# A change to a kernel

A Trainium2 kernel in Tile. Each change is traced through the code before it is run; then its result is given, and at the end why.

## The inputs

From the reference program:

~~~python
D_MODEL = 1024
BATCH = 1
SEQ = 2048
DEPTH = 1
HEAD_DIM = 64
D_MIX = D_MODEL
D_CONV = D_MIX // 2
D_ATTN = D_MIX - D_CONV
N_HEADS = D_ATTN // HEAD_DIM
CONV_WIDTH = 3
DILATED_BRANCHES = ((128, 1), (512, 4), (2048, 16))
BLOCK = 128
D_FF = ((-(-8 * D_MODEL // 3) + 255) // 256) * 256
D_IN = 3 * D_CONV + 3 * D_ATTN
EPS = 1e-6
kernel_name = "hybrid_shortconv_dilated_swa_swiglu"
_drawn_inputs = setup_inputs
def setup_inputs(seed: int = 0) -> dict:
    key = jax.random.key(seed)
    ks = jax.random.split(key, 13)
    f32 = jnp.float32
    def gain(k_, n):
        return 1.0 + 0.05 * jax.random.normal(k_, (DEPTH, n), f32)
    return {
        "x": jax.random.normal(ks[0], (BATCH, SEQ, D_MODEL), f32),
        "g_mix": gain(ks[1], D_MODEL),
        "w_in": jax.random.normal(ks[2], (DEPTH, D_MODEL, D_IN), f32) * D_MODEL ** -0.5,
        "conv_w": jax.random.normal(ks[3], (DEPTH, CONV_WIDTH, D_CONV), f32) * CONV_WIDTH ** -0.5,
        "g_q": gain(ks[4], HEAD_DIM),
        "g_k": gain(ks[5], HEAD_DIM),
        "g_conv_out": gain(ks[6], D_CONV),
        "g_attn_out": gain(ks[7], D_ATTN),
        "w_out": jax.random.normal(ks[8], (DEPTH, D_MIX, D_MODEL), f32) * D_MIX ** -0.5,
        "g_ffn": gain(ks[9], D_MODEL),
        "w_gate": jax.random.normal(ks[10], (DEPTH, D_MODEL, D_FF), f32) * D_MODEL ** -0.5,
        "w_up": jax.random.normal(ks[11], (DEPTH, D_MODEL, D_FF), f32) * D_MODEL ** -0.5,
        "w_down": jax.random.normal(ks[12], (DEPTH, D_FF, D_MODEL), f32) * D_FF ** -0.5,
    }
def setup_inputs(seed=0):
    import zlib
    import numpy as np
    out = dict(_drawn_inputs(seed))
    spreads = {}
    factors = {}
    for name, (base, spread) in spreads.items():
        noise = np.random.default_rng([zlib.crc32(name.encode()), seed]).standard_normal(out[name].shape)
        drawn = base * np.exp(spread * noise) if base else spread * noise
        out[name] = __import__('jax').numpy.asarray(drawn.astype(out[name].dtype))
    for name, factor in factors.items():
        out[name] = (out[name] * factor).astype(out[name].dtype)
    return out
~~~

## The kernel

This version passes the check below. Parts that the changes do not touch are left out, as marked.

~~~python
from contextlib import ExitStack, nullcontext
from itertools import chain, islice
import math
import concourse.bass as bass
import concourse.tile as tile
from concourse import mybir
from concourse.masks import make_identity
F32 = mybir.dt.float32
F16 = mybir.dt.float16
I32 = mybir.dt.int32
AF = mybir.ActivationFunctionType
ALU = mybir.AluOpType
AX = mybir.AxisListType
PSUM = bass.MemoryType.PSUM
DRAM = bass.MemoryType.DRAM
P = 128
S = 2048
D = 1024
KC = D // P
NT = S // P
# ... lines 21 to 23 left out
HD = 64
EPS = 1e-6
class Builder:
# ... lines 27 to 87 left out
    def gains(self, pool, parts, tag, shift):
# ... lines 89 to 91 left out
        for ap in parts:
            n = ap.shape[0] // P
# ... lines 94 to 98 left out
    def weights(self, cols, ux, dst=None, raw=None):
        nc = self.nc
        C = sum(ap.shape[1] for ap in cols)
# ... lines 102 to 104 left out
        for ap in cols:
            n = ap.shape[1]
# ... lines 107 to 116 left out
        sg = self.wsm.tile([P, KC], F32, name="w_sg")
        nc.vector.tensor_scalar_mul(sg, self.g_in[0], s)
        for k in range(KC):
            nc.scalar.activation(wh[:, k], raw[:, k], AF.Copy, scale=sg[:, k:k + 1])
            nc.vector.scalar_tensor_tensor(wl[:, k], raw[:, k], sg[:, k:k + 1], wh[:, k], op0=ALU.mult, op1=ALU.subtract)
# ... lines 122 to 127 left out
    def spill_pair(self, cols, ux, dst, un):
        nc = self.nc
        raws = []
        for ap in cols:
            raw = self.wraw.tile([P, KC, 256], F32, name="wraw")
            nc.sync.dma_start(raw, ap.rearrange("(c p) n -> p c n", p=P))
            raws.append(raw)
        s, u = self.pow2(self.wsm, self.vmax(*(r.rearrange("p k c -> p (k c)") for r in raws)), "w", 13, 13)
        nc.vector.tensor_tensor(un, u, ux, op=ALU.mult)
        sg = self.wsm.tile([P, 4], F32, name="w_sg")
        nc.vector.tensor_scalar(sg, self.g_out[0][:, 4:8], s, 2.0 ** -9, op0=ALU.mult, op1=ALU.mult)
        for i, raw in enumerate(raws):
            wh = self.wsp.tile([P, KC, 256], F16, name="wh")
            wl = self.wsp.tile([P, KC, 256], F16, name="wl")
            for k, f in [(slice(0, 4), s)] + [(4 + k, sg[:, k:k + 1]) for k in range(4)]:
# ... lines 143 to 150 left out
        mm = self.nc.tensor.matmul
        for k in ks:
            self.pe = mm(ps, lhsT=lh(k), rhs=rh(k), start=k == ks[0], stop=False)
            mm(ps, lhsT=lh(k), rhs=rl(k), start=False, stop=False)
            mm(ps, lhsT=ll(k), rhs=rh(k), start=False, stop=k == ks[-1])
            yield
    def transpose(self, out, in_):
        return self.nc.sync.dma_start_transpose(out=out, in_=in_)
    def run(self):
        tc, nc, A = self.tc, self.nc, self.A
        with ExitStack() as ctx:
            cp = ctx.enter_context(tc.tile_pool(name="const", bufs=1))
            self.cp = cp
            dr = self.dr = ctx.enter_context(tc.tile_pool(name="dram", bufs=1, space=DRAM))
            self.d_ya = dr.tile([P, 4, S], F32, name="d_ya")
            self.d_v = [dr.tile([2, S, 2 * HD + 2], F16, name=f"d_v{g}") for g in range(4)]
            self.d_u = [[dr.tile([S, self.W], F32, name=f"d_u{h}_{b}") for b in range(2)] for h in range(H)]
            self.d_wo = [dr.tile([P, 2, KC, 512], F16, name=f"d_wo{g}") for g in range(2)]
            self.d_y = dr.tile([S, 512], F32, name="d_y")
            self.d_x1 = dr.tile([S, D], F32, name="d_x1")
            self.d_h = dr.tile([S // 2, 7, 2 * 512], F16, name="d_h")
            self.d_wd = [dr.tile([P, NF // 2, 2, 512], F16, name=f"d_wd{n}") for n in range(7)]
            self.d_a = dr.tile([P, NF, S], F32, name="d_a")
# ... lines 174 to 180 stand in the diff
            self.wq = ctx.enter_context(tc.tile_pool(name="wq", bufs=2))
            with ExitStack() as c1:
                e = c1.enter_context
                self.psmm = e(tc.tile_pool(name="psmm", bufs=3, space=PSUM))
                self.qk = e(tc.tile_pool(name="qk", bufs=2))
                self.mixer(c1)
                self.fs = ctx.enter_context(tc.tile_pool(name="fs", bufs=1, side="right"))
                self.fw = ctx.enter_context(tc.tile_pool(name="fw", bufs=15, side="right"))
                self.gs = ctx.enter_context(tc.tile_pool(name="gs", bufs=2, side="right"))
                self.psg = ctx.enter_context(tc.tile_pool(name="psg", bufs=4, space=PSUM, side="right"))
                self.out_b()
            self.ffn()
        self.otherwise()
    def setup(self):
        nc, A, cp = self.nc, self.A, self.cp
        self.g_in = self.gains(cp, [A["g_mix"][0]], "gin", 0)
        make_identity(nc, self.ident32)
        nc.vector.memset(self.ones, 1.0)
        for i, b in enumerate(self.SHIFTS):
            nc.vector.memset(self.eps[:, i:i + 1], 4.0 ** -b * EPS)
        nc.scalar.square(self.ones, self.ones)
        self.yamax = cp.tile([P, 16], F32, name="yamax")
        self.ssa = cp.tile([P, NT], F32, name="ssa")
        self.uq = cp.tile([P, 5], F32, name="uq")
        self.uo = self.uoa = cp.tile([P, 2], F32, name="uo")
        self.ga = cp.tile([P, 2, 4], F32, name="ga")
        self.rau = cp.tile([P, 2, NT], F32, name="rau")
        self.wc = cp.tile([P, 4, 3], F32, name="convw")
        for t in range(3):
            nc.scalar.dma_start(self.wc[:, :, t], A["conv_w"][0, t].rearrange("(c p) -> p c", p=P))
    def norm(self, i, xt, hl):
# ... lines 212 to 214 left out
        for j in range(n):
            nc.sync.dma_start(xt[j], self.A["x"][0][(i + j) * P:(i + j + 1) * P])
            nc.scalar.activation(hl[j][:, 0], xt[j], AF.Square, accum_out=ss[:, j:j + 1])
        r = self.rnorm(self.nxs, ss, n, D, f"nx{n}", self.XS)
        for j in range(n):
            h, l = hl[j][:, 0], hl[j][:, 1]
# ... lines 221 to 223 left out
            for q in range(2):
                self.sp = self.transpose(self.x[c][q][:, :, t], hl[j][:, q])
    def conv_steps(self, j, W, before=None, scratch=None):
# ... lines 227 to 234 left out
        for c in range(S // NC):
# ... lines 236 to 250 left out
            w1 = own[:, 0:2] if own is not None else pair(c, "qT").rearrange("p (a b) -> p a b", a=2)
# ... lines 252 to 262 left out
            else:
                nc.scalar.copy(cu[:, 0:2], prev[:, NC:NC + 2])
# ... lines 265 to 301 left out
    def conv_end(self, g):
        nc, cp = self.nc, self.cp
        o = slice(8 * g, 8 * g + 8)
        s, u = self.pow2(cp, self.vmax(self.yamax[:, o]), f"ya{g}", 13 - 9, 13 - 9)
        nc.vector.tensor_scalar_mul(self.ga[:, g], self.g_out[0][:, 0:4], s)
        v = cp.tile([P, 8], F32, name=f"cv_v{g}")
        nc.vector.tensor_scalar(v, self.ssa[:, o], 1.0 / 512, EPS, op0=ALU.mult, op1=ALU.add)
        r = self.rsqrt(cp, v, 8, f"cvr{g}")
        for m in range(2):
            nc.vector.tensor_scalar(self.rau[:, m, o], r, u, self.uoa[:, m:m + 1], op0=ALU.mult, op1=ALU.mult)
    def mixer(self, ctx):
# ... lines 313 to 316 left out
        with tc.tile_pool(name="keep", bufs=1) as self.keep:
            self.in_and_conv()
            self.attention()
    def in_and_conv(self):
        tc, nc, A = self.tc, self.nc, self.A
        w_in, w_out = A["w_in"][0], A["w_out"][0]
        self.d_wq = [self.dr.tile([P, 2, KC, 384], F16, name=f"d_wq{g}") for g in range(5)]
        with ExitStack() as c:
# ... lines 325 to 327 left out
            xp = self.xp = e(tc.tile_pool(name="nx", bufs=6))
# ... lines 329 to 334 left out
            ux = self.cp.tile([P, 1], F32, name="ux")
# ... lines 336 to 344 left out
            def norm(i, n):
                two = self.qk.tile([P, 2, D], F32, name="qT") if i <= 6 < i + n else None
# ... lines 347 to 350 left out
            for m in range(4):
                spills.append(lambda m=m: self.spill([w_in[:, o + m * P:o + (m + 1) * P] for o in (1536, 2048, 2560)], ux,
                                                     self.d_wq[m], self.uq[:, m:m + 1]))
            spills.append(lambda: self.spill(cols(3), ux, self.d_wq[4], self.uq[:, 4:5]))
            for m in range(2):
                spills.append(lambda m=m: self.spill_pair([w_out[:, 256 * q:256 * (q + 1)] for q in (2 * m, 2 * m + 1)],
                                                          self.g_out[1], self.d_wo[m], self.uo[:, m:m + 1]))
            for j in range(3):
# ... lines 359 to 372 left out
                if j == 1:
                    self.g_out = self.gains(self.cp, [A["g_conv_out"][0], A["g_attn_out"][0]], "gout", 9)
                n = -1
                for step in self.conv_steps(j, W, before):
# ... lines 377 to 379 left out
                    if j < 2 and n == (6, 2)[j]:
                        t1 = self.wq.tile([P, 2, KC, 384], F16, name="wq")
                        with tc.issue_after(self.dve.ins), tc.issue_after(self.sp.ins):
                            u1 = self.weights(cols(j + 1), ux, dst=(t1[:, 0], t1[:, 1]))[2]
                    elif n in ((9, 11), (5, 8, 11), (3, 8))[j]:
                        with tc.issue_after(self.sp.ins):
# ... lines 386 to 392 left out
    def attention(self):
        tc = self.tc
        with ExitStack() as c:
# ... lines 396 to 398 left out
            self.up = e(tc.tile_pool(name="up", bufs=1))
            self.at = e(tc.tile_pool(name="at", bufs=1))
            self.pools(e)
            self.attention_pairs()
    def attention_pairs(self):
# ... lines 404 to 427 left out
        sts = [dict() for _ in range(4)]
        for n, _ in enumerate(self.qkv_steps(0, sts[0])):
# ... lines 430 to 432 left out
        for g in range(4):
            a = self.attn_steps(g, sts[g])
            p = self.qkv_steps(g + 1, sts[g + 1]) if g < 3 else tail
# ... lines 436 to 439 left out
            for n, _ in enumerate(a):
                marks.append(self.pe_av.ins)
# ... lines 442 to 447 left out
    def tail_steps(self):
        nc, cp = self.nc, self.cp
# ... lines 450 to 476 left out
    def out_a(self, p):
# ... lines 478 to 484 left out
        xk = self.qk.tile([P, 2, D], F32, name="kb" if p % 2 else "qT")
# ... lines 486 to 492 left out
        for j in range(2):
# ... lines 494 to 506 left out
            self.x1[p].append(x1)
    def out_b(self):
        tc, nc, A = self.tc, self.nc, self.A
        with ExitStack() as c:
            e = c.enter_context
            op = self.op = e(tc.tile_pool(name="op", bufs=1))
            self.g_ffn = self.gains(self.cp, [A["g_ffn"][0]], "gffn", 0)
            self.u_ffn = self.cp.tile([P, 1], F32, name="u_ffn")
# ... lines 515 to 517 left out
            def prep(p):
# ... lines 519 to 521 left out
                for j in range(2):
                    tt = slice((p + 8 * j) * P, (p + 8 * j + 1) * P)
                    nc.sync.dma_start(yb[:, j, 0:512 - HD], self.d_y[tt, 0:512 - HD])
                ss = self.wsm.tile([P, 2, 2], F32, name="op_ss")
                hl = yh[:, p % 2]
# ... lines 527 to 529 left out
                for q, cs in enumerate((slice(0, cut), slice(cut, 512)) if p < 1 else (slice(0, 512),)):
                    for j in range(2):
                        nc.scalar.activation(hl[:, j, 0, cs], yb[:, j, cs], AF.Square, accum_out=ss[:, q, j:j + 1])
# ... lines 533 to 536 left out
                for j in range(2):
                    nc.scalar.activation(hl[:, j, 0], yb[:, j], AF.Copy, scale=r[:, j:j + 1])
                    nc.vector.scalar_tensor_tensor(hl[:, j, 1], yb[:, j], r[:, j:j + 1], hl[:, j, 0], op0=ALU.mult,
                                                   op1=ALU.subtract)
                    self.sp = self.transpose(mt[:, :, :, j].rearrange("p q k t -> p (q k) t"), hl[:, j].rearrange("p q c -> p (q c)"))
                return mt
            def tiles(p, mt):
# ... lines 544 to 547 left out
                for j in range(2):
# ... lines 549 to 558 left out
                    xs.append(xn)
# ... lines 560 to 568 left out
                for src, q, n in ((xs[0].rearrange("p (a b) -> p a b", a=2), 0, 2), (b22.unsqueeze(1), 2, 1),
                                  (t[:, 0:2], 3, 2), (t[:, 2:4], 5, 2)):
                    o = op.tile([P, n, 2, 512], F16, name=f"hl{q}", bufs=2 if n < 2 else 1)
                    nc.scalar.copy(o[:, :, 0], src)
# ... lines 573 to 577 left out
            for p in range(8):
                nx = prep(p + 1) if p < 7 else None
# ... lines 580 to 582 left out
                for n in {5: (0, 5), 6: (4, 1)}.get(p, ()):
                    with tc.issue_after(self.sp.ins):
                        self.ffn_load(self.big, n, 0, self.TAG[n])
                tiles(p, mt)
                mt = nx
                if p in (3, 5):
                    with tc.issue_after(self.dve.ins), tc.issue_after(self.act.ins), tc.issue_after(self.sp.ins):
                        self.Wn.append(self.left(A[("w_gate", "w_up")[len(self.Wn)]][0], 0))
# ... lines 591 to 598 left out
    def wsplit(self, x, s=None):
        w = self.fw.tile([P, 2, 4, P], F16, name="w")
        if s is None:
            self.nc.scalar.copy(w[:, 0], x)
# ... lines 603 to 607 left out
    def left(self, w, f):
# ... lines 609 to 616 left out
        sg = self.wsm.tile([P, KC], F32, name="w_sg")
        nc.vector.tensor_scalar_mul(sg, self.g_ffn[0], s)
        for k in range(KC):
            nc.scalar.activation(raw[:, k], raw[:, k], AF.Copy, scale=sg[:, k:k + 1])
# ... lines 621 to 655 left out
    def ffn(self):
# ... lines 657 to 659 left out
        with ExitStack() as c:
# ... lines 661 to 663 left out
            fp = e(tc.tile_pool(name="fd", bufs=1))
            amax = fp.tile([P, NP, 8], F32, name="amax")
            self.wpow = fp.tile([P, NP], F32, name="wpow")
            with ExitStack() as c2:
# ... lines 668 to 689 left out
                for f in range(NP):
                    W = Wn
                    for cc in range(2):
# ... lines 693 to 705 left out
                        sg = {}
                        def fin(x, ij, src):
                            if x == 0:
                                t = gp.tile([P, 512], F32, name="sg", bufs=4)
                                nc.scalar.activation(t, src, AF.Silu, scale=ug)
                                sg[ij] = t
                            else:
                                a = gp.tile([P, 512], F32, name="a", bufs=3)
                                nc.vector.scalar_tensor_tensor(a, src, uu, sg[ij], op0=ALU.mult, op1=ALU.mult)
# ... lines 715 to 718 left out
                        for x, (Wx, ps) in enumerate(((Wg, pg), (Wu, pu))):
# ... lines 720 to 725 left out
                            s1c = nc.scalar.copy(s1[x], ps[0])
# ... lines 727 to 742 left out
            with ExitStack() as c2:
# ... lines 744 to 746 left out
                sp = fp
# ... lines 748 to 750 left out
                def load_set(b):
                    f0, f1 = sets[b]
                    n_f = f1 - f0
                    m = sp.tile([P, 4], F32, name="am")
                    nc.vector.tensor_reduce(m[:, 0:n_f], amax[:, f0:f1], axis=AX.X, op=ALU.max)
                    nc.vector.tensor_tensor(m[:, 0:n_f], m[:, 0:n_f], self.wpow[:, f0:f1], op=ALU.mult)
                    s, u = self.pow2(sp, self.vmax(m[:, 0:n_f]), f"a{b}", 12, 24)
                    sf = sp.tile([P, 4], F32, name=f"asf{b}")
# ... lines 759 to 764 left out
                def fetch(b, p):
# ... lines 766 to 768 left out
                    for i in range(2):
                        for h in range(2):
                            self.sp = nc.sync.dma_start(raw[:, 0:n_f, 2 * i + h],
                                              self.d_a[:, f0 + NP * h:f1 + NP * h, (p + 8 * i) * P:(p + 8 * i + 1) * P])
                    return raw
                def prep(b, p, sf, raw):
# ... lines 775 to 783 left out
                    L = [None] * 7
                    for n in self.ORDER:
                        L[n] = self.fw.tile([P, 2, 4, P], F16, name="w")
                        nc.scalar.copy(L[n][:, 0, 0:n_f], src[n])
# ... lines 788 to 833 left out
                st = load_set(0)
                L = prep(0, 0, st[0], fetch(0, 0))
                second = fetch(0, 1)
                sp_ = self.sp
                for i in range(NT):
                    t = xp.tile([P, D], F32, name=f"x1_{i}")
                    x1.append(t)
# ... lines 841 to 844 left out
                for n, (b, p) in enumerate(work):
                    nx = []
                    def ahead():
                        if n + 1 < len(work):
                            b1, p1 = work[n + 1]
                            st1 = load_set(b1) if b1 != b else st
                            nx.extend((prep(b1, p1, st1[0], fetch(b1, p1) if n else second), st1))
                    if n:
                        ahead()
                    run(b, p, L, st[2], st[1], None if n else ahead)
                    if nx:
                        L, st = nx
class Fast(Builder):
    XS = 8
    RATE = 1.95
    def check(self):
        nc = self.nc
        nc.vector.tensor_single_scalar(self.dmin, self.dmin, 2.0 ** -6, op=ALU.is_lt)
        nc.vector.tensor_copy(self.low, self.vmax(self.dmin))
    def otherwise(self):
        rv = self.nc.values_load(self.low[0:1].bitcast(I32), min_val=0, max_val=0x3F800000,
                                 skip_runtime_bounds_check_because="it is 0.0 or 1.0")
        with self.tc.If(rv > 0):
            General(self.tc, self.A).run()
    def in_and_conv(self):
# ... lines 870 to 875 stand in the diff
            self.tmp = e(tc.tile_pool(name="tmp", bufs=3))
            self.cvx = e(tc.tile_pool(name="cvx", bufs=4, space=PSUM))
            self.pstr = e(tc.tile_pool(name="pstr", bufs=1, space=PSUM))
            early, norms = ExitStack(), ExitStack()
            self.cs = early.enter_context(tc.tile_pool(name="cs", bufs=2))
            xp = norms.enter_context(tc.tile_pool(name="nx", bufs=6, side="right"))
            self.nxs = norms.enter_context(tc.tile_pool(name="nxs", bufs=3, side="right"))
            self.setup()
            self.uoa = cp.tile([P, 2], F32, name="uoa")
            self.uc = cp.tile([P, 3], F32, name="uc")
            self.sv = cp.tile([P, 4], F32, name="sv")
            ux = self.ux = cp.tile([P, 1], F32, name="ux")
            nc.vector.tensor_scalar_mul(ux, self.g_in[1], 2.0 ** -self.XS)
            raw0 = self.wq.tile([P, 3, KC, P], F32, name="wq")
            t0 = self.wq.tile([P, 2, KC, 384], F16, name="wq")
            W = [None] * 3
            def first(m):
                cs = slice(m * P, (m + 1) * P)
                W[m] = self.weights([w_in[:, 512 * m:512 * m + P]], ux, dst=(t0[:, 0, :, cs], t0[:, 1, :, cs]),
                                    raw=raw0[:, m])
            def norm(i, n):
                two = self.qk.tile([P, 2, D], F32, name="qT") if i <= 6 < i + n else None
                self.norm(i, [two[:, k - 6] if k in (6, 7) else xp.tile([P, D], F32, name="nx_x") for k in range(i, i + n)],
# ... lines 899 to 914 left out
            for step in self.conv_steps(0, W, before):
# ... lines 916 to 918 left out
                if n == 6:
# ... lines 920 to 923 left out
                    with tc.issue_after(self.dve.ins), tc.issue_after(self.sp.ins):
# ... lines 925 to 930 left out
            for g in range(4):
                Wg = Wn
                for i in range(4):
                    with ExitStack() as behind:
# ... lines 935 to 938 left out
                        if (g, i) == (0, 2):
                            self.g_out = self.gains(cp, [A["g_conv_out"][0], A["g_attn_out"][0]], "gout", 9)
# ... lines 941 to 945 left out
    def operands(self, g):
# ... lines 947 to 956 left out
        sg = self.wsm.tile([P, KC], F32, name="w_sg")
        nc.vector.tensor_scalar_mul(sg, self.g_in[0], s)
        for k in range(KC):
            nc.scalar.activation(raw[:, k], raw[:, k], AF.Copy, scale=sg[:, k:k + 1])
# ... lines 961 to 963 left out
        def split(n, src):
            W[n] = self.ring.tile([P, 2, 4, 192], F16, name="w")
            hi, lo = (W[n][:, q].rearrange("p k (a d) -> p k a d", a=3) for q in range(2))
            nc.scalar.copy(hi, src)
# ... lines 968 to 971 left out
    def qk_constants(self):
        nc, A, kp = self.nc, self.A, self.keep
# ... lines 974 to 993 left out
    def project(self, g, c, W):
# ... lines 995 to 1033 left out
                      nc.vector.scalar_tensor_tensor(vl, fv, sv, vh, op0=ALU.mult, op1=ALU.subtract).ins]
        rows = slice(512 * c, 512 * (c + 1))
        for h in range(2):
            nc.sync.dma_start(self.d_v[g][h, rows].rearrange("(t p) c -> p t c", p=P),
                              vs[:, h].rearrange("p t x d -> p t (x d)"))
        ss, r, t = (fq.tile([P, 16], F32, name=nm) for nm in ("qk_ss", "qkr_y", "qkr_t"))
        nc.vector.tensor_reduce(ss, nv.rearrange("p x b d -> p (x b) d"), axis=AX.X, op=ALU.add)
        nc.scalar.activation(t, ss, AF.Ln, scale=1.0 / HD, bias=self.lnb[:, 0:1])
        nc.scalar.activation(r, t, AF.Exp, scale=-0.5, bias=self.lnb[:, 1:2])
        nc.vector.tensor_scalar(ss, ss, 1.0 / HD, EPS, op0=ALU.mult, op1=ALU.add)
        nc.vector.scalar_tensor_tensor(t, r, -0.5 * 2.0 ** -22, r, op0=ALU.mult, op1=ALU.mult)
        nc.vector.tensor_tensor(t, t, ss, op=ALU.mult)
        nc.vector.scalar_tensor_tensor(r, t, 1.5, r, op0=ALU.add, op1=ALU.mult)
        p = nc.gpsimd
        p.tensor_tensor(nv, fi[:, :, 0:128].rearrange("p x (b d) -> p x b d", b=2),
                        r.rearrange("p (x b) -> p x b", b=2).unsqueeze(3).broadcast_to([P, 8, 2, HD]), op=ALU.mult)
        nk = nv[:, :, 1]
        hl = self.qkhl
        self.marks.append(p.tensor_tensor(nk, nk, self.kgain.unsqueeze(1).broadcast_to([P, 8, HD]), op=ALU.mult).ins)
        for h in range(2):
            q, k = n[:, h, :, 0], n[:, h, :, 1]
            nc.scalar.copy(hl[:, :, h, 0], q)
            nc.scalar.copy(hl[:, :, 2 + h], k.unsqueeze(2).broadcast_to([P, 4, 2, HD]))
            p.tensor_tensor(hl[:, :, h, 1], q, hl[:, :, h, 0], op=ALU.subtract)
# ... lines 1058 to 1063 stand in the diff
        for m in range(3):
            o = 512 * m + (j + 1) * P
            nc.sync.dma_start(raw[:, :, m * P:(m + 1) * P], w_in[:, o:o + P].rearrange("(c p) n -> p c n", p=P))
        s, u = self.pow2(self.wsm, self.vmax(raw.rearrange("p k c -> p (k c)")), "w", 13, 13)
        nc.vector.tensor_tensor(self.uc[:, j:j + 1], u, self.ux, op=ALU.mult)
        sg = self.wsm.tile([P, KC], F32, name="w_sg")
        nc.vector.tensor_scalar_mul(sg, self.g_in[0], s)
        for k in range(KC):
            nc.scalar.activation(raw[:, k], raw[:, k], AF.Copy, scale=sg[:, k:k + 1])
        for m in range(3):
            w = self.tmp.tile([P, 2, KC, P], F16, name="t4")
            src = raw[:, :, m * P:(m + 1) * P]
            nc.scalar.copy(w[:, 0], src)
            nc.gpsimd.tensor_tensor(w[:, 1], src, w[:, 0], op=ALU.subtract)
            nc.sync.dma_start(self.d_wc[j][:, m], w)
    def spill_out(self, half, m):
        nc, w_out = self.nc, self.A["w_out"][0]
        raws = []
        for q in range(2):
            raw = self.tmp.tile([P, 4, 256], F32, name="t4")
            nc.sync.dma_start(raw, w_out[512 * half:512 * (half + 1), 512 * m + 256 * q:512 * m + 256 * (q + 1)]
                              .rearrange("(c p) n -> p c n", p=P))
            raws.append(raw)
        s, u = self.pow2(self.wsm, self.vmax(*(r.rearrange("p k c -> p (k c)") for r in raws)), "w", 13, 13)
        nc.vector.tensor_tensor((self.uoa, self.uo)[half][:, m:m + 1], u, self.g_out[1], op=ALU.mult)
        if half:
            sg = self.wsm.tile([P, 4], F32, name="w_sg")
            nc.vector.tensor_scalar(sg, self.g_out[0][:, 4:8], s, 2.0 ** -9, op0=ALU.mult, op1=ALU.mult)
            parts = [(k, sg[:, k:k + 1]) for k in range(4)]
        else:
            parts = [(slice(0, 4), s)]
        for q, raw in enumerate(raws):
# ... lines 1096 to 1098 left out
            nc.scalar.copy(w[:, 0], raw)
# ... lines 1100 to 1102 left out
    def conv_steps(self, j, W, before=None):
        nc, wc = self.nc, self.wc
        prev = late = None
        for c in range(4):
# ... lines 1107 to 1131 left out
            else:
                nc.scalar.copy(cu[:, 0:2], prev[:, 512:514])
            prev = cu
            nc.vector.scalar_tensor_tensor(cu[:, 2:514], ups, u, y, op0=ALU.mult, op1=ALU.mult)
            nc.scalar.activation(y, cu[:, 2:514], AF.Copy, scale=wc[:, j, 2:3])
            nc.vector.scalar_tensor_tensor(y, cu[:, 1:513], wc[:, j, 1:2], y, op0=ALU.mult, op1=ALU.add)
            nc.vector.scalar_tensor_tensor(y, cu[:, 0:512], wc[:, j, 0:1], y, op0=ALU.mult, op1=ALU.add)
            yield True
            gb, u = yield from gemm(1)
            self.dve = nc.vector.scalar_tensor_tensor(y, gb, u, y, op0=ALU.mult, op1=ALU.mult)
            nc.sync.dma_start(self.d_ya[:, j, t], y)
            at = c % 2 * 8 + 2 * j + c // 2
            nc.vector.tensor_reduce(self.yamax[:, at:at + 1], y, axis=AX.X, op=ALU.max,
                                    apply_absolute_value=True)
            s2 = self.sq[c] if j == 1 else self.cs.tile([P, 512], F32, name="c2", bufs=2)
            nc.scalar.activation(s2, y, AF.Square)
            if j > 1:
                nc.gpsimd.tensor_tensor(self.sq[c], self.sq[c], s2, op=ALU.add)
                s2 = self.sq[c]
            yield True
            late = s2 if j in (0, 3) else None
        self.last = late
    def load_pair(self, g, st):
        nc = self.nc
        for i, (nm, x) in enumerate((("qT", "qT"), ("ka", "ka"), ("kb", "kl"))):
            st[x] = self.qk.tile([P, 2, S], F16, name=nm, bufs=2)
# ... lines 1158 to 1169 stand in the diff
        t = self.vp.tile([P, NT, 2 * HD + 2], F16, name="v", bufs=2)
        if b == 1:
            for n in (0, 2):
                nc.sync.dma_start(t.rearrange("p (n r) c -> p n (r c)", n=4)[:, n:n + 2],
                                  dv.rearrange("(n p r) c -> p n (r c)", n=4, r=4)[:, n:n + 2])
        elif b == 2:
            nc.sync.dma_start(t.rearrange("p r c -> p (r c)"), dv.rearrange("(p r) c -> p (r c)", r=16))
        else:
            nc.sync.dma_start(t, dv.rearrange("(n p) c -> p n c", p=P))
        return t
    def attn_steps(self, g, st, nx):
        nc = self.nc
        uv = self.at.tile([P, 1], F32, name="uv")
        nc.vector.tensor_scalar_mul(uv, self.uq[:, g:g + 1], 2.0 ** 17)
# ... lines 1184 to 1196 stand in the diff
                ts = slice(c, c + n)
                bm = self.at.tile([P, NT], F32, name="bm", bufs=2)[:, 0:n]
                X = [r[:, ts] for r in (U[h, 0], R[h, 1], R[h, 2])]
# ... lines 1200 to 1206 stand in the diff
                nc.vector.tensor_scalar_mul(bm, bm, uv)
                y = self.y7[:, ts] if last else X[0][:, :, 0:HD]
# ... lines 1209 to 1215 stand in the diff
                    return q[:, u * P:(u + n) * P]
                if b == 1:
                    return q16.rearrange("p (x j) (n a) -> p j n x a", j=4, n=4)[:, u % 4, u // 4:u // 4 + n]
                return q16[:, u]
            def keys(u):
                o, d = ((u * P, 1), (u // 4 * 512 + u % 4, 4), (u, 16))[b]
                return [k[:, o:o + (P - 1) * d + 1:d] for k in (ka, kl)]
            step = 4 if b == 1 else 1
            if b == 1:
                tiles = [[4 * n + j for j in (j0, j0 + 1) for n in (n0, n0 + 1)] for n0 in (0, 2) for j0 in (0, 2)]
            else:
                tiles = [list(range(u0, u0 + 4)) for u0 in ((0, 8, 4, 12) if last and b == 0 else range(0, NT, 4))]
            for us in tiles:
                av = self.psav.tile([P, 4, HD + 1], F32, name="av")
                for pr in ((us,) if b == 2 else (us[0:2], us[2:4])):
                    if b == 2:
                        runs = [(u, u, 1) for u in pr]
                    else:
                        u, w = pr
                        runs = [(u, u, 2), (w, w, 1)]
                        if u >= step:
                            runs.insert(0, (u - step, u, 1))
                    at, o = {}, 0
                    sp = self.pss.tile([P, 512], F32, name="s")
                    for kb_, u, n in runs:
                        for i, k in enumerate(keys(kb_)):
                            nc.tensor.matmul(sp[:, o:o + n * P], lhsT=k, rhs=queries(u, n), start=i == 0, stop=i == 1)
# ... lines 1243 to 1255 stand in the diff
                    for u in pr:
                        ops = [(et[:, x, at[kb_, u]], Vb[:, kb_, c:c + HD + 1]) for x, c in ((0, 0), (0, HD + 1), (1, 0))
                               for kb_ in (u - step, u) if (kb_, u) in at]
                        for n_, (p_, v_) in enumerate(ops):
                            self.pe_av = nc.tensor.matmul(av[:, us.index(u)], lhsT=p_, rhs=v_, start=n_ == 0,
# ... lines 1261 to 1270 stand in the diff
                du = self.d_u[2 * g + h][b - 1]
                if b == 1:
                    for x in range(4):
                        nc.sync.dma_start(du.rearrange("(n a x r) c -> x a n (r c)", n=4, x=4, r=4)[x],
                                          Ub.rearrange("p (n r) c -> p n (r c)", n=4)[32 * x:32 * x + 32])
                else:
                    nc.sync.dma_start(du.rearrange("(p r) c -> p (r c)", r=16), Ub.rearrange("p r c -> p (r c)"))
# ... lines 1278 to 1284 stand in the diff
        self.psav = e(tc.tile_pool(name="psav", bufs=2, space=PSUM))
    def few(self):
# ... lines 1287 to 1303 stand in the diff
        nc.vector.tensor_scalar(self.bound, m, -HD ** 0.5, 15 * math.log(2.0), op0=ALU.mult, op1=ALU.add)
    def attention(self):
        with self.tc.tile_pool(name="q16", bufs=1) as self.q16:
            super().attention()
    def attention_pairs(self):
        nc, at = self.nc, self.at
        self.cs = at
        self.sq = [self.row[:, 0:512], self.row[:, 512:1024]] + [at.tile([P, 512], F32, name=f"sq{c}") for c in (2, 3)]
# ... lines 1312 to 1318 stand in the diff
                pass
        marks, done, lag = [], 0, 12
        n = 0
        for g in range(4):
            for _ in self.attn_steps(g, sts[g], sts[g + 1]):
                marks.append(self.pe_av.ins)
                with self.tc.issue_after(marks[n - lag]) if n >= lag else nullcontext():
                    while done < self.RATE * (n + 1):
                        next(fill, None)
                        done += 1
                n += 1
        for _ in fill:
            pass
    def fill(self):
        nc = self.nc
        def load(j):
            t = self.wq.tile([P, 3, 2, KC, P], F16, name="wq")
            nc.sync.dma_start(t, self.d_wc[j])
            return t
        t = load(0)
        for j in range(3):
            nx = load(j + 1) if j < 2 else None
            yield from self.conv_steps(j + 1, [(t[:, m, 0], t[:, m, 1], self.uc[:, j:j + 1])
                                               for m in range(3)])
            t = nx
        yield from self.tail_out()
class General(Builder):
    W = HD + 2
    RATES = (4.52, 3.49, 3.2, 2.1)
    def qkv_steps(self, g, st):
# ... lines 1349 to 1353 left out
        st["u"] = u
        yield
        qT = self.qk.tile([P, 2, 4, 4, P], F16, name="qT")
        ka, kl = (self.qk.tile([P, 4, 2, 512], F16, name=nm, bufs=2) for nm in ("ka", "kb"))
        dv = self.d_v[g]
        for i in range(0, NT, 4):
# ... lines 1360 to 1393 left out
            hl = self.qkhl
            for h in range(2):
                q, k = n4[:, :, h], n4[:, :, 2 + h]
                nc.scalar.copy(hl[:, h, :, 0], q)
                nc.scalar.copy(hl[:, 2 + h], k.unsqueeze(2).broadcast_to([P, 4, 2, HD]))
                nc.gpsimd.tensor_tensor(hl[:, h, :, 1], q, hl[:, h, :, 0], op=ALU.subtract)
                nc.gpsimd.tensor_tensor(hl[:, 4 + h, :, 0], k, hl[:, 2 + h, :, 0], op=ALU.subtract)
            for n_, dst in enumerate((qT.rearrange("p h j n t -> p (h j) n t")[:, :, i // 4],
                                      ka[:, i // 4].rearrange("p h (j t) -> p (h j) t", j=4),
                                      kl[:, i // 4].rearrange("p h (j t) -> p (h j) t", j=4))):
                self.transpose(dst, hl[:, 2 * n_:2 * n_ + 2].rearrange("p h j x d -> p (h j x d)"))
            yield
        st.update(qT=qT, ka=ka, kl=kl)
    def load_v(self, g, h, b):
        nc = self.nc
        dv = self.d_v[g][h]
        t = self.vp.tile([P, NT, 2 * HD + 2], F16, name="v", bufs=2)
# ... lines 1411 to 1415 left out
        else:
            for r in range(4):
                nc.sync.dma_start(t[32 * r:32 * r + 32], dv.rearrange("(n p r) c -> r p n c", n=NT, r=4)[r])
        return t
    def attn_steps(self, g, st):
        nc = self.nc
        uv = self.at.tile([P, 1], F32, name="uv")
        nc.vector.tensor_scalar_mul(uv, st["u"], 2.0 ** 20)
        V, U, R = {}, {}, {}
        for h, b in [(h, b) for h in range(2) for b in (1, 2, 0)]:
            qT = st["qT"][:, h]
            ka, kl = (st[x][:, :, h] for x in ("ka", "kl"))
            if b == 1:
                qn = self.at.tile([P, S], F16, name="qn", bufs=1)
                for n in range(4):
                    nc.gpsimd.tensor_copy(qn[:, n * 512:(n + 1) * 512].rearrange("p (t j) -> p t j", j=4),
                                          qT[:, :, n].rearrange("p j t -> p t j"))
            V[h, b] = self.load_v(g, h, b)
            last = g == 3 and h == 1
            def combine(c, n):
                ts = slice(c, c + n)
                bm = self.at.tile([P, NT], F32, name="bm", bufs=2)[:, 0:n]
                w = self.at.tile([P, 3, NT], F32, name="cw", bufs=2)[:, :, 0:n]
                X = [r[:, ts] for r in (U[h, 0], R[h, 1], R[h, 2])]
                nc.vector.tensor_tensor(bm, X[0][:, :, HD + 1], X[1][:, :, HD + 1], op=ALU.min)
                nc.vector.tensor_tensor(bm, bm, X[2][:, :, HD + 1], op=ALU.min)
                for q in range(3):
                    nc.vector.tensor_tensor(w[:, q], bm, X[q][:, :, HD + 1], op=ALU.subtract)
                nc.scalar.activation(w, w, AF.Exp)
                X = [x[:, :, 0:HD + 1] for x in X]
                e = nc.vector if last else nc.gpsimd
                for q in range(3):
                    e.tensor_tensor(X[q], X[q], w[:, q].unsqueeze(2).broadcast_to([P, n, HD + 1]), op=ALU.mult)
                e.tensor_tensor(X[1], X[1], X[2], op=ALU.add)
                e.tensor_tensor(X[0], X[0], X[1], op=ALU.add)
                nc.vector.reciprocal(bm, X[0][:, :, HD])
                nc.vector.tensor_scalar_mul(bm, bm, uv)
                y = self.y7[:, ts] if last else X[0][:, :, 0:HD]
                e.tensor_tensor(y, X[0][:, :, 0:HD], bm.unsqueeze(2).broadcast_to([P, n, HD]), op=ALU.mult)
                if not last:
                    i = (2 * g + h) * HD
                    nc.sync.dma_start(self.d_y.rearrange("(t p) c -> p t c", p=P)[:, :, i:i + HD], y)
            Ub = U[h, b] = self.up.tile([P, NT, HD + 2], F32, name="u", bufs=3)
            Vb = V[h, b]
            def query(u):
                if b == 0:
                    return qn[:, u * P:(u + 1) * P]
                if b == 1:
                    return qT[:, u % 4, u // 4]
                return qT[:, u % 4].rearrange("p n t -> p (n t)")[:, u // 4::4]
# ... lines 1466 to 1477 left out
            mask = self.masks[b == 0]
            def has_prev(u):
                return 1 if (b == 0 and u > 0) or (b == 1 and u >= 4) else 0
            for u0 in (0, 8, 4, 12) if last and b == 0 else range(0, NT, 4):
                av = self.psav.tile([P, 4, HD + 1], F32, name="av")
                four = not has_prev(u0 + 3)
                for us in (range(u0, u0 + 4),) if four else (range(u0, u0 + 2), range(u0 + 2, u0 + 4)):
                    blocks = [(u, x) for u in us for x in range(1 - has_prev(u), 2)]
                    nb = len(blocks)
                    at = {u: slice(P * blocks.index((u, 1 - has_prev(u))), P * blocks.index((u, 1)) + P) for u in us}
                    sp = self.pss.tile([P, 512], F32, name="s")
                    for u in us:
# ... lines 1490 to 1492 left out
                        for x in range(len(hi)):
                            o = sp[:, at[u].start + x * w:at[u].start + (x + 1) * w]
                            nc.tensor.matmul(o, lhsT=query(u), rhs=hi[x], start=True, stop=False)
                            nc.tensor.matmul(o, lhsT=query(u), rhs=lo[x], start=False, stop=True)
                    sm = self.ep.tile([P, 512], F32, name="sm", bufs=2) if four else sp
                    for u in us:
                        nc.vector.tensor_tensor_reduce(sm[:, at[u]], sp[:, at[u]], mask[:, P - P * has_prev(u):256],
                                                       accum_out=Ub[:, u, HD + 1:HD + 2], op0=ALU.add,
                                                       op1=ALU.min, scale=self.nkap, scalar=3e38)
                    et = self.ep.tile([P, 8, P], F16, name="et", bufs=4)[:, 0:2 * nb]
                    for u in us:
                        nc.scalar.activation(sm[:, at[u]], sm[:, at[u]], AF.Exp, scale=-1.0, bias=Ub[:, u, HD + 1:HD + 2])
                    w = nb * P
                    if four:
# ... lines 1507 to 1509 left out
                        nc.scalar.copy(et[:, 0:nb], pt)
                        nc.vector.tensor_tensor(et[:, nb:2 * nb], pt, et[:, 0:nb], op=ALU.subtract)
                    else:
                        eh = self.ep.tile([P, 8 * P], F16, name="eh", bufs=4)[:, 0:2 * w]
                        nc.scalar.copy(eh[:, 0:w], sm[:, 0:w])
                        nc.vector.tensor_tensor(eh[:, w:2 * w], sm[:, 0:w], eh[:, 0:w], op=ALU.subtract)
                        self.transpose(et, eh)
                    for u in us:
# ... lines 1518 to 1520 left out
                        for n_, (p_, v_) in enumerate(ops):
                            self.pe_av = nc.tensor.matmul(av[:, u - u0], lhsT=p_, rhs=v_, start=n_ == 0,
                                                          stop=n_ == len(ops) - 1)
                    yield
                nc.scalar.copy(Ub[:, u0:u0 + 4, 0:HD + 1], av)
                if last and b == 0:
                    combine(u0, 4)
            if b > 0:
                du = self.d_u[2 * g + h][b - 1]
                if b == 1:
                    nc.sync.dma_start(du.rearrange("(n p r) c -> p n (r c)", n=4, r=4),
                                      Ub.rearrange("p (n r) c -> p n (r c)", n=4))
                else:
                    nc.sync.dma_start(du.rearrange("(p r) c -> p (r c)", r=16), Ub.rearrange("p r c -> p (r c)"))
                t = R[h, b] = self.up.tile([P, NT, HD + 2], F32, name=f"r{b}")
                nc.sync.dma_start(t, du.rearrange("(b p) c -> p b c", p=P))
            elif not last:
                combine(0, NT)
    def pools(self, e):
        tc = self.tc
        self.pss = e(tc.tile_pool(name="pss", bufs=3, space=PSUM))
        self.pst = e(tc.tile_pool(name="pst", bufs=1, space=PSUM))
        self.psav = e(tc.tile_pool(name="psav", bufs=1, space=PSUM))
    def few(self):
        return self.pst.tile([P, 4, P], F32, name="pt")[:, 0, 0:4]
    def constants(self, m, u):
        nc = self.nc
        self.masks = []
        for name, pattern in (("mask", [[1, P]]), ("mask4", [[1, 4], [4, 32]])):
            mask = self.at.tile([P, 256], F32, name=name)
            nc.gpsimd.memset(mask, 0.0)
            for x, sg in ((0, 1), (1, -1)):
                m = mask[:, x * P:(x + 1) * P]
                if len(pattern) > 1:
                    m = m.rearrange("p (j t) -> p j t", j=4)
                nc.gpsimd.affine_select(m, m, pattern=[[sg * a, n] for a, n in pattern], compare_op=ALU.is_ge,
                                        fill=-1e30, base=0, channel_multiplier=-sg)
            self.masks.append(mask)
# ... lines 1559 to 1566 left out
def kernel(**inputs):
# ... lines 1568 to 1574 left out
    for name in _INS:
        a = _np.ascontiguousarray(inputs[name])
        arrays[f"in_{name}_dram"] = a
        args[name] = nc.dram_tensor(f"in_{name}_dram", a.shape, _mybir.dt.from_np(a.dtype), kind="ExternalInput").ap()
    out = nc.dram_tensor("out_0_dram", (1, S, D), F32, kind="ExternalOutput").ap()
# ... lines 1580 to 1584 left out
~~~

## The check

Each version is built for the chip and then run in the instruction-level simulator with its race detector on. The run must end, and the outputs must be finite and agree with the reference within bounds. A version can fail by a data race, a semaphore race, a deadlock, NaN or inf, wrong values, a read of memory that it has not written, or a refusal by the build. The simulator fills memory that was never written with NaN and refuses most reads of bytes that still belong to an earlier tile. Tile gives a tile its slot at its first write; tiles of one tag take their slots in the order in which the code first writes them, while other ready work may be reordered; a deadlock over slots is found when the kernel is built.

## Change 1, to the kernel above

~~~diff
--- before.py
+++ after.py
@@ -174,7 +174,7 @@
             self.ident32 = cp.tile([P, P], F32, name="ident32")
             self.ones = cp.tile([P, 1], F32, name="ones")
             self.eps = cp.tile([P, 3], F32, name="eps")
-            self.dmin = cp.tile([P, 11], F32, name="dmin")
+            self.dmin = cp.tile([P, 18], F32, name="dmin")
             self.low = cp.tile([P, 1], F32, name="low")
             self.wsm = ctx.enter_context(tc.tile_pool(name="wsm", bufs=3))
             self.big = ctx.enter_context(tc.tile_pool(name="big", bufs=1))
@@ -870,6 +870,7 @@
         tc, nc, A = self.tc, self.nc, self.A
         w_in, cp, dr = A["w_in"][0], self.cp, self.dr
         self.d_wc = [dr.tile([P, 3, 2, KC, P], F16, name=f"d_wc{j}") for j in range(3)]
+        self.d_q16 = [dr.tile([S, 2 * P], F16, name=f"d_q16{g}") for g in range(4)]
         self.d_qk = [dr.tile([S, 6 * P], F16, name=f"d_qk{g}") for g in range(4)]
         with ExitStack() as c:
             e = c.enter_context
@@ -1058,6 +1059,9 @@
             p.tensor_tensor(hl[:, :, 4 + h, 0], k, hl[:, :, 2 + h, 0], op=ALU.subtract)
         nc.sync.dma_start(self.d_qk[g][rows].rearrange("(j p) c -> p j c", p=P),
                           hl.rearrange("p j i x d -> p j (i x d)"))
+        for a in range(8):
+            nc.sync.dma_start(self.d_q16[g].rearrange("(r c j a) e -> c a r j e", r=NT, c=4, j=4)[c, a],
+                              hl[16 * a:16 * a + 16, :, 0:2].rearrange("p j i x d -> p j (i x d)"))
     def spill_conv(self, j):
         nc, w_in = self.nc, self.A["w_in"][0]
         raw = self.wq.tile([P, KC, 384], F32, name="wq")
@@ -1158,12 +1162,9 @@
             for c in range(4):
                 o = slice(512 * c, 512 * (c + 1))
                 self.transpose(st[x][:, :, o], self.d_qk[g][o, 256 * i:256 * (i + 1)])
-        st.setdefault("q16", [None, None])
-    def regroup(self, st, h):
-        t = st["q16"][h] = self.q16.tile([P, NT, P], F16, name="q16", bufs=2)
-        for n in range(4):
-            self.nc.gpsimd.tensor_copy(t[:, :, 32 * n:32 * n + 32],
-                                       st["qT"][:, h, 512 * n:512 * (n + 1)].rearrange("p (a r) -> p r a", r=NT))
+        st["q16"] = self.q16.tile([P, 2, NT, P], F16, name="q16", bufs=2)
+        for r in range(0, NT, 4):
+            self.transpose(st["q16"][:, :, r:r + 4].rearrange("p h r a -> p h (r a)"), self.d_q16[g][P * r:P * (r + 4)])
     def load_v(self, g, h, b):
         nc = self.nc
         dv = self.d_v[g][h]
@@ -1184,13 +1185,9 @@
         U, R = {}, {}
         for h, b in [(h, b) for h in range(2) for b in (1, 2, 0)]:
             q, ka, kl = (st[x][:, h] for x in ("qT", "ka", "kl"))
-            q16 = st["q16"][h]
-            if (h, b) == (0, 2):
-                self.regroup(st, 1)
+            q16 = st["q16"][:, h]
             if (h, b) == (1, 1) and g < 3:
                 self.load_pair(g + 1, nx)
-            if (h, b) == (1, 0) and g < 3:
-                self.regroup(nx, 0)
             Vb = self.load_v(g, h, b)
             last = g == 3 and h == 1
             def combine(c, n):
@@ -1200,7 +1197,7 @@
                 e = nc.vector if last else nc.gpsimd
                 e.tensor_tensor(X[1], X[1], X[2], op=ALU.add)
                 e.tensor_tensor(X[0], X[0], X[1], op=ALU.add)
-                d = 2 * g + h + c // 4
+                d = 2 * (2 * g + h) + c // n
                 nc.vector.tensor_reduce(self.dmin[:, d:d + 1], X[0][:, :, HD], axis=AX.X, op=ALU.min)
                 nc.vector.tensor_scalar_max(bm, X[0][:, :, HD], 2.0 ** -7)
                 nc.vector.reciprocal(bm, bm)
@@ -1209,7 +1206,7 @@
                 e.tensor_tensor(y, X[0][:, :, 0:HD], bm.unsqueeze(2).broadcast_to([P, n, HD]), op=ALU.mult)
                 if not last:
                     i = (2 * g + h) * HD
-                    nc.sync.dma_start(self.d_y.rearrange("(t p) c -> p t c", p=P)[:, :, i:i + HD], y)
+                    nc.sync.dma_start(self.d_y.rearrange("(t p) c -> p t c", p=P)[:, ts, i:i + HD], y)
             Ub = U[h, b] = self.up.tile([P, NT, HD + 1], F32, name="u", bufs=3)
             def queries(u, n):
                 if b == 0:
@@ -1243,13 +1240,17 @@
                         for x in range(n):
                             at[kb_, u + x * step] = slice(o + x * P, o + (x + 1) * P)
                         o += n * P
-                    if b < 2:
-                        nc.vector.tensor_tensor(sp[:, 0:o], sp[:, 0:o], self.masks[b][:, 512 - o:512], op=ALU.add)
                     e = self.ep.tile([P, 512], F32, name="sm", bufs=3)[:, 0:o]
                     nc.scalar.activation(e, sp[:, 0:o], AF.Exp, scale=self.kap, bias=self.bound)
-                    if b == 2:
-                        nc.gpsimd.affine_select(e, e, pattern=[[0, 4], [1, P]], compare_op=ALU.is_ge, fill=0.0, base=0,
-                                                channel_multiplier=-1)
+                    bl = e.rearrange("p (n c) -> p n c", c=P)
+                    d0 = o // P % 2
+                    for m, sg in ((bl, 1),) if b == 2 else ((bl[:, 1 - d0::2], 1), (bl[:, d0::2], -1)):
+                        pattern = [[0, m.shape[1]], [sg, P]]
+                        if b == 1:
+                            m = m.rearrange("p n (j t) -> p n j t", j=4)
+                            pattern[1:] = [[sg, 4], [4 * sg, 32]]
+                        nc.gpsimd.affine_select(m, m, pattern=pattern, compare_op=ALU.is_ge, fill=0.0, base=0,
+                                                channel_multiplier=-sg)
                     et = self.ep.tile([P, 2, 512], F16, name="et", bufs=4)[:, :, 0:o]
                     nc.scalar.copy(et[:, 0], e)
                     nc.vector.tensor_tensor(et[:, 1], e, et[:, 0], op=ALU.subtract)
@@ -1261,10 +1262,10 @@
                                                           stop=n_ == len(ops) - 1)
                     yield
                 if b == 1:
-                    nc.scalar.copy(Ub.rearrange("p (n r) c -> p r n c", n=4)[:, us[0] % 4:us[0] % 4 + 2, us[0] // 4:us[0] // 4 + 2],
-                                   av.rearrange("p (r n) c -> p r n c", r=2))
+                    nc.vector.tensor_copy(Ub.rearrange("p (n r) c -> p r n c", n=4)[:, us[0] % 4:us[0] % 4 + 2, us[0] // 4:us[0] // 4 + 2],
+                                          av.rearrange("p (r n) c -> p r n c", r=2))
                 else:
-                    nc.scalar.copy(Ub[:, us[0]:us[0] + 4], av)
+                    nc.vector.tensor_copy(Ub[:, us[0]:us[0] + 4], av)
                 if last and b == 0:
                     combine(us[0], 4)
             if b > 0:
@@ -1278,7 +1279,8 @@
                 t = R[h, b] = self.up.tile([P, NT, HD + 1], F32, name=f"r{b}")
                 nc.sync.dma_start(t, du.rearrange("(b p) c -> p b c", p=P))
             elif not last:
-                combine(0, NT)
+                combine(0, 8)
+                combine(8, 8)
     def pools(self, e):
         tc = self.tc
         self.pss = e(tc.tile_pool(name="pss", bufs=3, space=PSUM))
@@ -1287,17 +1289,6 @@
         return self.pss.tile([P, 512], F32, name="s")[:, 0:4]
     def constants(self, m, u):
         nc = self.nc
-        self.masks = []
-        for b in range(2):
-            mask = self.keep.tile([P, 512], F32, name=f"mask{b}")
-            nc.gpsimd.memset(mask, 0.0)
-            for x in range(4):
-                sg = 1 if x % 2 else -1
-                t = mask[:, x * P:(x + 1) * P].rearrange("p (x a) -> p x a", x=4)
-                pattern = [[32 * sg, 4], [sg, 32]] if b == 0 else [[sg, 4], [4 * sg, 32]]
-                nc.gpsimd.affine_select(t, t, pattern=pattern, compare_op=ALU.is_ge, fill=-1e30, base=0,
-                                        channel_multiplier=-sg)
-            self.masks.append(mask)
         self.kap = self.keep.tile([P, 1], F32, name="kap")
         nc.vector.tensor_scalar_mul(self.kap, u, HD ** -0.5 * 2.0 ** -22)
         self.bound = self.keep.tile([P, 1], F32, name="bound")
@@ -1312,7 +1303,6 @@
         self.y7 = self.row.rearrange("p (t d) -> p t d", d=HD)
         sts = [dict() for _ in range(5)]
         self.load_pair(0, sts[0])
-        self.regroup(sts[0], 0)
         fill = self.fill()
         with self.tc.issue_after(self.pe.ins):
             for _ in islice(fill, 24):
~~~

### Trace

1. Hunks in order.
 - `dmin` grows from 11 to 18 F32 columns in pool `const`.
 - New DRAM tiles `d_q16{g}`, `[2048, 256]` F16, four of them.
 - `project` gets eight stores per `(g, c)` from `hl` into `d_q16[g]`.
 - `load_pair` drops `setdefault` and `regroup`. Tag `q16` becomes `[P, 2, NT, P]` F16 with `bufs=2`, filled by four DMA transposes.
 - `attn_steps` takes `st["q16"][:, h]` and loses two `regroup` calls.
 - `combine`: the index becomes `d = 2 * (2 * g + h) + c // n`, and the `d_y` store uses `ts`.
 - Score masks: the vector add on PSUM `sp` goes; `affine_select` runs on `e` for every branch.
 - Evacuation of `av` moves from ScalarE to VectorE.
 - `combine(0, NT)` becomes `combine(0, 8)` and `combine(8, 8)`.
 - `constants` loses `masks`; `attention_pairs` loses the first `regroup`.

2. Columns of `dmin`. Do the indices cover 0 to 17 exactly? For (g,h)=(0,0), `combine(0, 8)` gives 0 and `combine(8, 8)` gives 0 + 8//8 = 1. For (1,1) the base is 6, giving 6 and 7. For (3,0) the base is 12, giving 12 and 13. For (3,1), `combine(us[0], 4)` has c in 0, 8, 4, 12, so 14 + 0, 2, 1, 3 = 14 to 17. That is 14 + 4 = 18 columns, each written once. `check` reads all of `self.dmin`, and no column is unwritten.

3. Rows of the new store. `"(r c j a) e -> c a r j e"` with r=16, c=4, j=4 gives a = 2048/256 = 8. After `[c, a]` the destination is `[16, 4, 256]`. The source `hl[16a:16a+16, :, 0:2]` flattened is `[16, 4, 256]`. `project` stores `d_qk` as `"(j p) c -> p j c"` over `rows`, so hl[p, j] is token 512c + 128j + p. With p = 16a + r the token is 512c + 128j + 16a + r. The destination row is 128r + 32c + 8j + a.
 - First: c=0, a=0, r=0, j=0: token 0, row 0.
 - Middle: c=2, a=3, r=5, j=1: token 1024+128+48+5 = 1205, row 640+64+8+3 = 715. 1205 = 16·75 + 5 and 128·5 + 75 = 715.
 - Last: c=3, a=7, r=15, j=3: token 2047, row 2047.
 The row is always 128·(token mod 16) + token//16. The removed `regroup` put token 512n + 16a + r at `[r, 32n + a]`, the same place. Four values of c times eight of a times 64 rows fill all 2048 rows.

4. Which part of `hl`? Indices i=0,1 are `hl[:, :, h, 0]` (q high) and `hl[:, :, h, 1]` (the subtraction). Both are written before the stores, and the existing `d_qk` store reads them too. Only dim 0 steps partitions, in line with the DMA rule of the Trainium skill (DMA: Bandwidth & Descriptors); i, x, d merge into 256 contiguous elements. `hl` is a reused tile, so the next `project` must wait for eight more readers. They are ordinary tile accesses, whose WAR waits are generated from the access history.

5. The transposes. For r=0, 4, 8, 12 the source is `d_q16[g][128r : 128r+512]`, `[512, 256]` F16; the destination `[:, :, r:r+4]` seen as `p h (r a)` is `[128, 2, 512]`. The retained call `self.transpose(st[x][:, :, o], self.d_qk[g][o, ...])` has identical shapes, with out[p, h, t] = in[t, 128h+p]. Thus row 128r + a' lands at `q16[:, h, r, a']`. The dtype is two bytes, the destination is SBUF and the row count is a multiple of 16. Could two transposing streams corrupt each other? Every one of them goes through `nc.sync.dma_start_transpose`, one stream. The read of DRAM follows 32 writes to the same DRAM tile; all `project` calls belong to `in_and_conv`, which `mixer` runs before `attention`, so the tracked RAW waits exist.

6. Slots of `q16`. Pair 0 takes slot A. At g=0, (1,1), `load_pair(1, nx)` takes slot B while A is in use. At g=1, (1,1), pair 2 needs A, last read by pair 0's (1,0) matmuls, which precede in code and depend on nothing from pair 2. At g=2, pair 3 reuses B likewise. No cycle forms. `sts` entries start as empty dicts, and `st["q16"]` is set by `load_pair` before `attn_steps` indexes it, for g=0 by the explicit first call.

7. Reads through `q16`. `st["q16"][:, h]` is `[P, 16, 128]`. Branch 2 takes `q16[:, u]`: tokens 16a' + u, matching keys at offset u, step 16. Branch 1 takes r = 4x + j and column 32n + a: token 512n + 16a + 4x + j, so position in the block is 4a + x. Unchanged.

8. Mask blocks. Which are diagonal? `runs` for a pair with a predecessor is (u-step→u), (u→u), (u→w), (w→w): four blocks, o=512, `d0 = 0`. `bl[:, 1::2]` gets sg=1 (blocks 1, 3) and `bl[:, 0::2]` gets sg=-1 (0, 2). Without predecessor: (u→u), (u→w), (w→w), o=384, `d0 = 1`; `bl[:, 0::2]` = blocks 0, 2 diagonal, `bl[:, 1::2]` = block 1 previous, count 1. The old slice `masks[b][:, 512 - o:512]` began at x=0 or x=1 with odd x diagonal: the same assignment. For b=1, us = [4n+j, 4(n+1)+j], so w = u + 4 = u + step and the argument holds.

9. Mask patterns. b=0: old 32x + a over columns 32x + a is the column number; new `[sg, P]` is the same. b=1: old `[[sg, 4], [4 * sg, 32]]`; new `pattern[1:]` sets those and keeps `[0, n]` in front, for m of shape `[P, n, 4, 32]`; position x + 4a agrees with step 7. b=2: `bl` is `[P, 4, 128]` with `[[0, 4], [1, 128]]`, as before. The sign `channel_multiplier=-sg` is kept.

10. Masking after the exponential. Could an unmasked score overflow? `bound` is one constant per partition, `-HD ** 0.5 * m + 15 ln 2`, applied to all scores of a query regardless of mask; branch 2 already exponentiates before selecting. The lines that form m are left out. With q and k normalised times gains near 1, |score| in the exponent stays around 8 or 10 even under the largest gains, far below F32 overflow, and `fill=0.0` overwrites the masked entries. The old -1e30 also ended as exp = 0.

11. Engines. `affine_select` reads and writes SBUF `e`, never PSUM, so GpSimd is legal; each Q7 core keeps to its own partitions and the two selects touch disjoint blocks. That it accepts three free dimensions is the least supported operand: the Trainium skill does not say, though its SBUF page describes operands as up to 4-D tensors. Consumers `nc.scalar.copy(et[:, 0], e)` and the subtraction come after in code.

12. `av` evacuation by VectorE: one PSUM input, F32 SBUF output, shapes `[P, 2, 2, 65]` on both sides for b=1 and `[P, 4, 65]` otherwise. The PSUM page of the Trainium skill allows it, and same-bank pairs across engines are serialized. `sp` now loses its VectorE accessors, leaving PE write and ScalarE read.

13. Split `combine`. X slices, `bm` `[:, 0:8]`, the broadcast `[P, 8, 64]` and `d_y[:, ts, i:i+64]` all have 8 tiles. The halves cover 0:8 and 8:16, with every `Ub` of branch 0 written earlier.

14. Space. `q16` goes from 2·4096 to 2·8192 bytes (+8192); the masks give back 2·2048 (−4096); `dmin` adds 28 bytes before padding. Net is about +4 KiB in attention. The sizes of `big` and other pools are left out, so no total can be formed. This remains open.

15. Weighing. The indices, masks, slots and orders close. The riskiest new access is the transposed read of `d_q16`, closed by the row identity 128·(token mod 16) + token//16 in step 3. The residual risks are the unformed space total, then the multi-dimensional `affine_select`. The forecast is a pass.

Verdict before the run: it passes the check (chance of passing: 82 in 100).

### Result

The version passed the check.

## Why change 1 passed

A near version read memory that it had not written, or went out of bounds:

~~~text
RuntimeError: Attempt to read data for sbuf tensor dmin_97 (id: 9) accessed memory that's partially uninitialized
~~~

From that version to this one:

~~~diff
--- before.py
+++ after.py
@@ -175,5 +175,5 @@
             self.ones = cp.tile([P, 1], F32, name="ones")
             self.eps = cp.tile([P, 3], F32, name="eps")
-            self.dmin = cp.tile([P, 32], F32, name="dmin")
+            self.dmin = cp.tile([P, 18], F32, name="dmin")
             self.low = cp.tile([P, 1], F32, name="low")
             self.wsm = ctx.enter_context(tc.tile_pool(name="wsm", bufs=3))
~~~

The place most easily broken is `dmin`, because `nc.vector.tensor_single_scalar(self.dmin, self.dmin, 2.0 ** -6, op=ALU.is_lt)` reads every column in one instruction, so the declared width must equal the number of columns written. The code decides this, together with the check's rule that memory never written may not be read.

`d = 2 * (2 * g + h) + c // n` gives two columns to each of the seven (g, h) before the last, through `combine(0, 8)` and `combine(8, 8)`: columns 0 to 13. The last one calls `combine(us[0], 4)` with c = 0, 8, 4, 12 and gets 14, 16, 15, 17. Together that is 14 + 4 = 18, each written once by the `tensor_reduce` into `self.dmin[:, d:d + 1]`, and the declaration is `[P, 18]`.

The near version declared `[P, 32]` and differs only there. Its columns 18 to 31, fourteen of them, are written by no printed line, and the run stopped with `dmin_97` "partially uninitialized". The message names the tensor but not the reading instruction; the whole-tile read in `check` is the likely one. The kernel before the change matched too: 7 columns plus 4 made its 11.

The trace in hindsight. Step 2 decided it: it enumerated columns 0 to 17, each written once, and noted that `check` reads the whole tile.

Step 6 is false in "last read by pair 0's (1,0) matmuls". Branch 0 queries come from `q`; `q16` is last read in (1, 2), which also precedes the reuse of the slot, so its conclusion stands.

Step 10's "around 8 or 10" is a guess resting on left-out lines that form `m`. Step 14 could form no total, and step 11 left the multi-dimensional `affine_select` open. The pass settles for the build and simulator that space suffices and that the operand is accepted; the chip was not run.

To carry over. When a change alters how many columns of a statistics tile are written and a later instruction reads the whole tile, enumerate the write indices over every call and match them to the declared width, since a wider tile fails as surely as colliding indices mislead.
